# A change to a kernel

A Trainium2 kernel in Tile. Each change is traced through the code before it is run; then its result is given, and at the end why.

## The inputs

From the reference program:

~~~python
D_MODEL = 1024
BATCH = 1
SEQ = 1024
DEPTH = 1
HEAD_DIM = 64
POOL_WIDTH = D_MODEL // 4
POOL_WINDOWS = (2, 4, 8, 16)
POOL_GROUPS = len(POOL_WINDOWS)
POOL_GROUP_DIM = POOL_WIDTH // POOL_GROUPS
ATTN_WIDTH = D_MODEL - POOL_WIDTH
ATTN_HEADS = ATTN_WIDTH // HEAD_DIM
DILATION_CFG = ((128, 1), (512, 4), (2048, 16))
N_DIL = len(DILATION_CFG)
HEADS_PER_DIL = ATTN_HEADS // N_DIL
ATTN_OUT_WIDTH = HEADS_PER_DIL * HEAD_DIM
IN_PROJ_WIDTH = POOL_WIDTH + 3 * ATTN_WIDTH
OUT_PROJ_WIDTH = POOL_WIDTH + ATTN_OUT_WIDTH
ROT_DIM = HEAD_DIM // 4
ROPE_THETA = 500000.0
D_FF = 11 * D_MODEL // 4
CONV_WIDTH = 3
BLOCK = 128
NORM_EPS = 1e-6
N_MOD = 6
kernel_name = "hybrid_pool_dilated_attn_convffn_block"
_drawn_inputs = setup_inputs
def setup_inputs(seed: int = 0) -> dict:
    key = jax.random.key(seed)
    ks = jax.random.split(key, 20)
    f32 = jnp.float32
    nrm = lambda k, shape, s: jax.random.normal(k, shape, f32) * s
    L = DEPTH
    return {
        "x": nrm(ks[0], (BATCH, SEQ, D_MODEL), 1.0),
        "c": nrm(ks[1], (BATCH, D_MODEL), 1.0),
        "positions": jnp.broadcast_to(jnp.arange(SEQ, dtype=jnp.int32), (BATCH, SEQ)),
        "w_ada": nrm(ks[2], (L, D_MODEL, N_MOD * D_MODEL), D_MODEL ** -0.5),
        "b_ada": nrm(ks[3], (L, N_MOD * D_MODEL), 0.02),
        "g_pre_mix": 1.0 + nrm(ks[4], (L, D_MODEL), 0.05),
        "g_post_mix": 1.0 + nrm(ks[5], (L, D_MODEL), 0.05),
        "g_pre_ffn": 1.0 + nrm(ks[6], (L, D_MODEL), 0.05),
        "g_post_ffn": 1.0 + nrm(ks[7], (L, D_MODEL), 0.05),
        "w_in": nrm(ks[8], (L, D_MODEL, IN_PROJ_WIDTH), D_MODEL ** -0.5),
        "w_pool": nrm(ks[9], (L, POOL_GROUPS, POOL_GROUP_DIM, POOL_GROUP_DIM), POOL_GROUP_DIM ** -0.5),
        "b_pool": nrm(ks[10], (L, POOL_GROUPS, POOL_GROUP_DIM), 0.02),
        "pool_scale": 1.0 + nrm(ks[11], (L, POOL_WIDTH), 0.05),
        "w_out": nrm(ks[12], (L, OUT_PROJ_WIDTH, D_MODEL), OUT_PROJ_WIDTH ** -0.5),
        "w_up": nrm(ks[13], (L, D_MODEL, 2 * D_FF), D_MODEL ** -0.5),
        "conv_w": nrm(ks[14], (L, CONV_WIDTH, D_FF), CONV_WIDTH ** -0.5),
        "conv_b": nrm(ks[15], (L, D_FF), 0.02),
        "w_down": nrm(ks[16], (L, D_FF, D_MODEL), D_FF ** -0.5),
    }
def setup_inputs(seed=0):
    import zlib
    import numpy as np
    out = dict(_drawn_inputs(seed))
    spreads = {}
    factors = {'b_pool': 5.37, 'conv_b': 7.711}
    for name, (base, spread) in spreads.items():
        noise = np.random.default_rng([zlib.crc32(name.encode()), seed]).standard_normal(out[name].shape)
        drawn = base * np.exp(spread * noise) if base else spread * noise
        out[name] = __import__('jax').numpy.asarray(drawn.astype(out[name].dtype))
    for name, factor in factors.items():
        out[name] = (out[name] * factor).astype(out[name].dtype)
    return out
~~~

## The kernel

This version passes the check below. Parts that the changes do not touch are left out, as marked.

~~~python
from contextlib import ExitStack
import numpy as np
import concourse.bass as bass
import concourse.tile as tile
from concourse import mybir
from concourse._compat import with_exitstack
F32 = mybir.dt.float32
F32R = mybir.dt.float32r
I32 = mybir.dt.int32
AF = mybir.ActivationFunctionType
ALU = mybir.AluOpType
P = 128
S = 1024
D = 1024
NT = S // P
NK = D // P
DFF = 2816
NC_FF = DFF // P
EPS = 1e-6
NEG = -1e30
HD = 64
# ... lines 22 to 25 left out
def _two_pi_parts():
    rest, parts = 2.0 * np.pi, []
    for _ in range(4):
        e = np.floor(np.log2(rest)) - 7
        c = np.floor(rest / 2.0**e) * 2.0**e
        parts.append(float(c))
        rest -= c
    parts.append(float(np.float32(rest)))
    return parts
COLS = {}
def _layout():
    at = 0
    for name, n in (
        ("g_pre_mix", 8), ("g_post_mix", 8), ("g_pre_ffn", 8), ("g_post_ffn", 8), ("b_ada", 48), ("c", 8),
        ("b_pool", 2), ("pool_scale", 2), ("conv_b", NC_FF), ("conv_w0", NC_FF), ("conv_w1", NC_FF),
        ("conv_w2", NC_FF), ("freq", 8),
# ... lines 42 to 53 left out
NCONST = _const_layout()
LAST_X = (8, 6)
TURN_AT = ((5, 4, 0, 0), (6, 2, 0, 1), (6, 7, 1, 0), (7, 2, 1, 1), (8, 3, 2, 0), (8, 7, 2, 1), (9, 7, 3, 0), (10, 3, 3, 1))
START = "a0 x0 i0 x1 x2 x3 x4 x5 w0 a1 w1 a2 a3 w2 a4 a5 w3 a6 a7 x6 x7 m0"
WARM = (5, 5, 5)
NB = 2
NRM = 6
RT = 3
SPL = 3
MU = 2
LAG_0 = 8
ON_ACT = ((4, 0), (6, 1))
MSPL = 6
# ... lines 67 to 75 stand in the diff
SLOTS = ((2, 3), (4, 5), (0, 1), (6, 7))
LAG_QK, LAG_T, LAG_PV, LAG_AT, LAG_S, LAG_K, GAP = 9, 7, 4, 11, 16, 4, 4
@with_exitstack
def block_kernel(ctx: ExitStack, tc: tile.TileContext, x, pos, cols, rows, consts, w_ada_a, w_ada_b, w_in_u,
# ... lines 80 to 91 stand in the diff
        return PS[:, b, :] if n is None else PS[:, b, :n]
    def copy(eng, o, i):
        if eng is nc.scalar:
            nc.scalar.activation(o, i, AF.Copy)
        else:
            eng.tensor_copy(o, i)
    cst = cp.tile([P, NCONST], F32, name="cst")
    col = cp.tile([P, NCOL], F32, name="col")
    posi = cp.tile([P, NT], I32, name="posi")
    nc.sync.dma_start(col, cols)
    nc.sync.dma_start(posi, pos)
    early = CONST["band"][0]
    def cs(name):
        return cst[:, CONST[name][0]:CONST[name][1]]
    def cl(name, j=None):
        a, b = COLS[name]
        return col[:, a:b] if j is None else col[:, a + j:a + j + 1]
    ident, band, pairs = cs("ident"), cs("band"), cs("pairs")
    one = cp.tile([P, 1], F32, name="one")
    nc.vector.memset(one, 1.0)
    onesr = cp.tile([P, P], F32R, name="onesr")
    nc.vector.tensor_copy(onesr, one.to_broadcast([P, P]))
    ones = onesr.bitcast(F32)
    epst = cp.tile([P, 1], F32, name="epst")
    nc.vector.memset(epst, EPS)
    def root(ssq, n=1, scale=1.0 / D):
        sd = sp.tile([P, n], F32, name="sd", tag="sm_sd")
        nc.scalar.activation(sd, ssq, AF.Sqrt, bias=epst, scale=scale)
        return sd
    def newton(sd, mean, n=1):
        r0 = sp.tile([P, n], F32, name="r0", tag="sm_r0")
        nc.vector.reciprocal(r0, sd)
        v = sp.tile([P, n], F32, name="v", tag="sm_v")
        mean(v)
        for i in range(n):
            c = slice(i, i + 1)
            nc.vector.tensor_scalar(v[:, c], v[:, c], r0[:, c], r0[:, c], op0=ALU.mult, op1=ALU.mult)
        nc.vector.tensor_scalar(v, v, -0.5, 1.5, op0=ALU.mult, op1=ALU.add)
        return r0, v
    def rsqrt_parts(ssq, sd, n=1):
        return newton(sd, lambda v: nc.vector.tensor_scalar(v, ssq, 1.0 / D, EPS, op0=ALU.mult, op1=ALU.add), n)
# ... lines 133 to 135 left out
    def split(raw, wh, wl, hi_eng=None, lo_eng=None):
        copy(hi_eng or nc.scalar, wh, raw)
        (lo_eng or nc.vector).tensor_tensor(wl, raw, wh.bitcast(F32), ALU.subtract)
    def load_raw(src, n):
        raw = rp.tile([P, n], F32, name="raw", tag="raw")
        nc.sync.dma_start(raw, src)
        return raw
    def load_piece(src, n, lo_eng=None):
        raw = load_raw(src, n)
        wh = wp.tile([P, n], F32R, name="wh", tag="wh")
        wl = wp.tile([P, n], F32R, name="wl", tag="wl")
        split(raw, wh, wl, lo_eng=lo_eng)
        return wh, wl
    xv = x.rearrange("(t p) d -> p t d", p=P)
    def wide(name):
        parts = [r2.tile([P, 2, D], F32, name=f"{name}0", tag="r2a"), r2.tile([P, 2, D], F32, name=f"{name}1", tag="r2b"),
                 r2.tile([P, 4, D], F32, name=f"{name}2", tag="r2c")]
# ... lines 153 to 155 left out
    nc.scalar.activation(cact, cl("c"), AF.Silu)
# ... lines 157 to 167 left out
    hh = r1.tile([P, NK, S], F32R, name="hh", tag="ra")
    hl_ = [r1.tile([P, n, S], F32R, name="hl", tag=t) for n, t in ((4, "rb0"), (2, "rb1"), (2, "rb2"))]
# ... lines 170 to 174 left out
    def proj_mm(o, t, ws, k):
        wh, wl = ws[k // 2]
        c0 = (k % 2) * 384
        a, b = hh[:, k, t * P:(t + 1) * P], hl[k][:, t * P:(t + 1) * P]
        nc.tensor.matmul(o, a, wh[:, c0:c0 + 384], start=k == 0, stop=False)
        nc.tensor.matmul(o, a, wl[:, c0:c0 + 384], start=False, stop=False)
        nc.tensor.matmul(o, b, wh[:, c0:c0 + 384], start=False, stop=k == 7)
    NS = 6
    ET = mybir.EngineType
# ... lines 184 to 188 left out
    def angles():
        nc.vector.tensor_copy(posf, posi)
        nc.vector.tensor_tensor(ang, posf[:, :, None].to_broadcast([P, NT, 8]),
                                cl("freq")[:, None, :].to_broadcast([P, NT, 8]), ALU.mult)
        nc.vector.tensor_scalar(turns, ang, INV_2PI, MAGIC, op0=ALU.mult, op1=ALU.add)
        nc.vector.tensor_scalar(turns, turns, MAGIC, None, op0=ALU.subtract)
        for part in _two_pi_parts():
            nc.vector.scalar_tensor_tensor(ang, turns, -part, ang, op0=ALU.mult, op1=ALU.add)
        nc.vector.tensor_scalar(ang, ang, 3.1415925, -3.1415925, op0=ALU.min, op1=ALU.max)
        nc.scalar.activation(sin, ang, AF.Sin)
        nc.scalar.activation(cos, ang, AF.Sin, scale=0.5)
        nc.vector.tensor_mul(cos, cos, cos)
        nc.vector.tensor_scalar(cos, cos, -2.0, 1.0, op0=ALU.mult, op1=ALU.add)
    inner = ExitStack()
    bq = inner.enter_context(tc.tile_pool(name="bq", bufs=1))
    uscr = [None] + [tc.dram_tile([S, 2 * UW], F32, name=f"uscr{g}") for g in (1, 2)]
    vscr = [None] + [tc.dram_tile([S, P], F32, name=f"vscr{g}") for g in (1, 2)]
# ... lines 206 to 212 left out
    def evac(un, t, b):
        m, j = divmod(t, 2)
        if m not in un.qs:
            un.qs[m] = bq.tile([P, 2, 256], F32, name="qs", tag="qs", bufs=2)
        nc.scalar.activation(un.qs[m][:, j], PS[:, b, 0:256], AF.Copy)
        if un.g == 0:
            nc.vector.tensor_copy(un.V[:, t], PS[:, b, 256:384])
            return
        vs = bq.tile([P, P], F32, name="vs", tag="vs", bufs=3)
        nc.vector.tensor_copy(vs, PS[:, b, 256:384])
        if un.g == 1:
            dst = vscr[1].rearrange("(r n i) c -> n i r c", r=4, n=2)[t // 4, 32 * (t % 4):32 * (t % 4) + 32]
        else:
            dst = vscr[2].rearrange("(r i) c -> i r c", r=16)[8 * t:8 * t + 8]
        nc.sync.dma_start(dst, vs)
    def rope(un, m):
        q4 = un.qs[m].rearrange("p t (a d) -> p t a d", d=HD)
        t1, t2 = q4[:, :, :, 0:8], q4[:, :, :, 8:16]
        cb = cos[:, 2 * m:2 * m + 2, None, :].to_broadcast([P, 2, 4, 8])
        sb = sin[:, 2 * m:2 * m + 2, None, :].to_broadcast([P, 2, 4, 8])
        tm = bq.tile([P, 4, 2, 4, 8], F32, name="tm", tag="tm", bufs=2)
        nc.vector.tensor_mul(tm[:, 0], t1, cb)
        nc.vector.tensor_mul(tm[:, 1], t2, sb)
        nc.vector.tensor_mul(tm[:, 2], t2, cb)
        nc.vector.tensor_mul(tm[:, 3], t1, sb)
        nc.vector.tensor_sub(t1, tm[:, 0], tm[:, 1])
        nc.vector.tensor_add(t2, tm[:, 2], tm[:, 3])
    un = Unit(0, None)
    with tc.tile_pool(name="st", bufs=2) as st:
        wa, raws = [], []
        def load(what, i):
            if what == "x":
                nc.sync.dma_start(xt[i], xv[:, i])
            elif what == "i":
                nc.sync.dma_start(cst[:, :early], consts[:, :early])
            elif what == "m":
                nc.sync.dma_start(cst[:, early:], consts[:, early:])
            elif what == "w":
                raws.append(load_raw(w_in_u[0, :, 2 * i:2 * i + 2, :], 768))
            else:
                w = st.tile([P, 8, 256], F32, name="wa", tag="wa", bufs=3)
                nc.sync.dma_start(w, w_ada_a[i])
                wa.append(w)
# ... lines 256 to 261 left out
        def norm_b(t, n=1):
            r0, v = rsqrt_parts(ssq[:, t:t + n], roots[t], n)
            for i in range(n):
                if (t, i) in ON_ACT:
                    nc.vector.tensor_scalar_mul(v[:, i:i + 1], v[:, i:i + 1], r0[:, i:i + 1])
                    nc.scalar.activation(xt[t + i], xt[t + i], AF.Copy, scale=v[:, i:i + 1])
                else:
                    nc.vector.tensor_scalar(xt[t + i], xt[t + i], r0[:, i:i + 1], v[:, i:i + 1], op0=ALU.mult,
                                            op1=ALU.mult)
        def mods(kc, part):
# ... lines 272 to 275 left out
                accs[kc] = st.tile([P, 2, 256], F32, name="acc", tag="acc", bufs=2)
                for i in range(2):
                    nc.vector.tensor_scalar_mul(accs[kc][:, i], w[:, 4 * i], cact[:, 4 * i:4 * i + 1])
            for j in ((1,), (2, 3))[part]:
                for i in range(2):
                    kb = 4 * i + j
# ... lines 282 to 306 left out
        def h_rest(g):
            h32 = st.tile([P, 8, 256], F32, name="wa", tag="wa", bufs=3)[:, 0:4]
            for i in range(4):
                k = 4 * g + i
                nc.scalar.activation(h32[:, i], PS[:, 6 + i // 2, (i % 2) * 256:(i % 2) * 256 + 256], AF.Identity,
                                     bias=bcol[:, k:k + 1], scale=acol[:, k:k + 1])
# ... lines 313 to 319 left out
        def piece(j):
            wh = wp.tile([P, 768], F32R, name="wh", tag="wh")
            wl = wp.tile([P, 768], F32R, name="wl", tag="wl")
            split(raws[j], wh, wl)
            ws.append((wh, wl))
        def proj(kc, part, ts_=range(NS)):
            wh, wl = ws[kc // 2]
# ... lines 327 to 334 left out
        def h_chunk(kc):
            h32 = st.tile([P, NS * P], F32, name="h32", tag="h32")
            nc.scalar.activation(h32, PS[:, 6:8, :].rearrange("p a b -> p (a b)")[:, 0:NS * P], AF.Identity,
                                 bias=bcol[:, kc:kc + 1], scale=acol[:, kc:kc + 1])
# ... lines 339 to 408 left out
    def mod_acc(s, hf):
        acc = cp.tile([P, 512], F32, name="macc", tag="macc")
        for kb in range(8):
            raw = mr[0].tile([P, 512], F32, name="mraw", tag="mraw", bufs=2)
# ... lines 413 to 418 left out
    def mod_row(s, brow, grow, o, mb, hf, later):
        acc = mod_acc(s, hf)
        sl = slice(hf * 512, (hf + 1) * 512)
        parts = []
        def parted():
            for name in ("mah", "mal"):
                parts.append(mr[0].tile([P, 512], F32R, name=name, tag="mraw", bufs=2))
# ... lines 426 to 435 left out
    def mod_col(s, mb, hf, use, later):
        acc = mod_acc(s, hf)
# ... lines 438 to 448 left out
    PAD = 16
# ... lines 450 to 455 left out
        def after(self, lag, fn, ok=None):
# ... lines 457 to 474 left out
    def y_part(t, hf, i):
        pb, c = y_bank(t), ORDER[i]
        wh, wl = wo[c]
        sl = slice(hf * 512, (hf + 1) * 512)
# ... lines 479 to 482 left out
    with tc.tile_pool(name="bp", bufs=1) as bp, tc.manual_schedule(engines={ET.PE}):
# ... lines 484 to 544 left out
        def score(un, b):
# ... lines 546 to 550 left out
            pm = bp.tile([P, 2, 256], F32, name="pm", tag="pm", bufs=2)
            U = bp.tile([P, 2, UW], F32, name="U", tag="U" if g else "U0", bufs=4)
            for h in range(2):
                hs = slice(64 * h, 64 * h + 64)
                nc.tensor.matmul(PS[:, 2 + h, 0:nk * P], qT[hs, b * P:(b + 1) * P], kT[hs, k0 * P:(b + 1) * P],
                                 start=True, stop=True)
            for h in range(2):
                nc.vector.tensor_tensor_reduce(out=pm[:, h, 0:nk * P], in0=PS[:, 2 + h, 0:nk * P], in1=mask,
                                               op0=ALU.add, op1=ALU.max, scale=1.0, scalar=-3e38,
                                               accum_out=U[:, h, HD:HD + 1])
            nm = bp.tile([P, 2], F32, name="nm", tag="nm", bufs=2)
            nc.vector.tensor_scalar_mul(nm, U[:, :, HD], -0.125)
            for h in range(2):
                nc.scalar.activation(pm[:, h, 0:nk * P], pm[:, h, 0:nk * P], AF.Exp, bias=nm[:, h:h + 1],
                                     scale=0.125, accum_out=U[:, h, HD + 1:HD + 2])
# ... lines 566 to 568 left out
        def turn_p(un, b, pm, U, nk, k0):
            tbk = tbank()
            for h in range(2):
                for kb in range(nk):
                    i = h * nk + kb
                    nc.tensor.transpose(PS[:, tbk, i * P:(i + 1) * P], pm[:, h, kb * P:(kb + 1) * P], ident)
            pt = bp.tile([P, 512], F32, name="pt", tag="pt", bufs=2)
            copy(nc.scalar if b % 2 else nc.vector, pt[:, 0:2 * nk * P], bank(tbk, 2 * nk * P))
            Q.after(LAG_PV, lambda: weigh(un, b, pt, U, nk, k0))
        def weigh(un, b, pt, U, nk, k0):
            g = un.g
            for h in range(2):
                for kb in range(nk):
                    i = h * nk + kb
                    nc.tensor.matmul(PS[:, 6, h * HD:(h + 1) * HD], pt[:, i * P:(i + 1) * P],
                                     un.V[:, k0 + kb, h * HD:(h + 1) * HD], start=kb == 0, stop=kb == nk - 1)
            copy(nc.vector if b % 2 else nc.scalar, U[:, :, 0:HD], bank(6, P).rearrange("p (h d) -> p h d", h=2))
# ... lines 586 to 593 left out
        def merge(pr, b, U):
            us = [U]
            for g in (1, 2):
                R = bp.tile([P, 2, UW], F32, name="R", tag=f"R{g}", bufs=2)
                nc.sync.dma_start(R.rearrange("p h c -> p (h c)"), uscr[g][b * P:(b + 1) * P])
                us.append(R)
            sm = bp.tile([P, 3, 2], F32, name="sm", tag="sm", bufs=2)
            mx = bp.tile([P, 2], F32, name="mx", tag="mx", bufs=2)
# ... lines 602 to 605 left out
            nc.scalar.activation(sm, sm, AF.Exp, scale=0.125)
            dn = bp.tile([P, 4, 2], F32, name="dn", tag="dn", bufs=2)
# ... lines 608 to 612 left out
            nc.vector.tensor_mul(sm, sm, dn[:, 3:4].to_broadcast([P, 3, 2]))
            at = bp.tile([P, 2, HD], F32, name="at", tag="at", bufs=2)
            for h in range(2):
                nc.vector.tensor_scalar_mul(at[:, h], us[1][:, h, 0:HD], sm[:, 1, h:h + 1])
                for g in (2, 0):
                    nc.vector.scalar_tensor_tensor(at[:, h], us[g][:, h, 0:HD], sm[:, g, h:h + 1], at[:, h],
                                                   op0=ALU.mult, op1=ALU.add)
            Q.after(LAG_AT, lambda: turn_a(pr, b, at))
        def turn_a(pr, b, at):
            tbk = tbank()
            nc.tensor.transpose(bank(tbk, P), at.rearrange("p h d -> p (h d)"), ident)
            ch, cw = cat[2 + pr]
            sl = slice(b * P, (b + 1) * P)
            nc.scalar.activation(ch[:, sl], bank(tbk, P), AF.Copy)
            nc.vector.tensor_tensor(cw[:, sl], bank(tbk, P), ch[:, sl].bitcast(F32), ALU.subtract)
        wpd = bp.tile([P, 2, P], F32, name="wpd", tag="wpd")
        bps = bp.tile([P, 2], F32, name="bps", tag="bps")
        def pool_setup():
# ... lines 631 to 634 left out
            nc.vector.tensor_mul(bps, cl("b_pool"), cl("pool_scale"))
        def pool(c, w, u, lag):
            wh, wl = w
            nc.vector.memset(u[:, 0:PAD], 0.0)
            for hf in range(2):
                o = bank(hf)
                for k in range(NK):
                    a, b = hh[:, k, hf * 512:(hf + 1) * 512], hl[k][:, hf * 512:(hf + 1) * 512]
                    ks = slice(k * P, (k + 1) * P)
                    nc.tensor.matmul(o, wh[:, ks], a, start=k == 0, stop=False)
                    nc.tensor.matmul(o, wh[:, ks], b, start=False, stop=False)
                    nc.tensor.matmul(o, wl[:, ks], a, start=False, stop=k == 7)
                    Q.tick()
                nc.scalar.activation(u[:, PAD + hf * 512:PAD + (hf + 1) * 512], o, AF.Copy)
            sa = rp.tile([P, PAD + S], F32, name="sa", tag="raw")
            sb = rp.tile([P, PAD + S], F32, name="sb", tag="raw")
            nc.vector.memset(sa[:, 0:PAD], 0.0)
            nc.vector.memset(sb[:, 0:PAD], 0.0)
            src, dst = u, sa
            steps = 2 if c == 0 else 4
            for s in range(steps):
                prt = slice(64 if s == steps - 1 else 0, P)
                sh = 1 << s
                if s == steps - 1:
                    nc.scalar.activation(dst[0:64, PAD:], src[0:64, PAD:], AF.Copy)
                nc.vector.tensor_add(dst[prt, PAD:], src[prt, PAD:], src[prt, PAD - sh:PAD + S - sh])
                src, dst = dst, (sb if dst is sa else sa)
            iw = cs("invw")[:, c:c + 1]
            invn = cst[:, CONST["invn"][0] + 16 * c:CONST["invn"][0] + 16 * c + 16]
            nc.vector.scalar_tensor_tensor(dst[:, PAD + 16:], src[:, PAD + 16:], iw, u[:, PAD + 16:], op0=ALU.mult,
                                           op1=ALU.subtract)
            nc.vector.tensor_mul(dst[:, PAD:PAD + 16], src[:, PAD:PAD + 16], invn)
            nc.vector.tensor_sub(dst[:, PAD:PAD + 16], dst[:, PAD:PAD + 16], u[:, PAD:PAD + 16])
            ch = r2.tile([P, 2, S], F32R, name=f"cat{c}", tag="r2a" if c else "r2b")
# ... lines 669 to 671 left out
        def pool_mix(c, u, mix, hf):
            sl = slice(PAD + hf * 512, PAD + (hf + 1) * 512)
            nc.tensor.matmul(bank(7), wpd[:, c], mix[:, sl], start=True, stop=True)
            nc.scalar.activation(u[:, sl], bank(7), AF.Identity, bias=bps[:, c:c + 1], scale=cl("pool_scale", c))
            split(u[:, sl], *[x[:, hf * 512:(hf + 1) * 512] for x in cat[c]])
        prev = None
        for ui in range(5):
# ... lines 679 to 683 left out
            if ui == 1:
                catB = r2.tile([P, 2, 2, S], F32R, name="catB", tag="r2c")
# ... lines 686 to 689 left out
            if MU <= ui <= MU + 2:
                for hf in range(2):
                    due = Q.slot + MLAG[hf]
                    later = lambda f, ahead=False, due=due: Q.at(due - MSPL * ahead, f)
                    if ui > MU:
                        mod_col(ui - MU, 7, hf, fin_shift if ui == MU + 1 else fin_scale, later)
                    elif hf:
# ... lines 697 to 705 left out
        pool(1, wps[0], r2.tile([P, PAD + S], F32, name="u1", tag="r2b"), 14)
        wps.append(load_piece(w_in_p[0], 1024))
# ... lines 708 to 710 left out
        pool(0, wps[1], bp.tile([P, PAD + S], F32, name="u0", tag="V", bufs=2), 12)
        for t in range(3):
            if t == 2:
                tb[0] = 6
            for i in range(3):
                for hf in range(2):
                    y_part(t, hf, i)
                    Q.tick()
        Q.run(True)
    inner.close()
    half = [P, 4, S // 2]
    a1 = r1.tile([P, 2, 2, 4, S // 2], F32R, name="a1", tag="ra")
    raw_a = r1.tile([P, 2, 4, S // 2], F32, name="raw_a", tag="rb0")
    a22, a11 = raw_a[:, 0], raw_a[:, 1]
    a21, a12 = (r1.tile(half, F32, name="raw_b", tag=f"rb{i}") for i in (1, 2))
# ... lines 726 to 731 stand in the diff
    if True:
        ep = mid.enter_context(tc.tile_pool(name="ep", bufs=1))
        st8 = [{} for _ in range(NT)]
        def y_mm(t, lo, hi):
            for n in range(lo, hi):
                y_part(t, n % 2, n // 2)
        def y_stats(t):
            d = st8[t]
            yv = PS[:, y_bank(t):y_bank(t) + 2, :].rearrange("p a b -> p (a b)")
            d["xr"] = ep.tile([P, D], F32, name="xr", tag="xr", bufs=6)
            nc.sync.dma_start(d["xr"], xv[:, t])
            d["x1"] = ep.tile([P, D], F32, name="x1", tag="x1", bufs=2)
            d["q"] = ep.tile([P, 4], F32, name="q1", tag="q1", bufs=3)
            junk = ep.tile([P, D], F32, name="junk", tag="junk")
            nc.scalar.activation(junk, yv, AF.Square, accum_out=d["q"][:, 0:1])
            d["sd"] = root(d["q"][:, 0:1])
        def y_norm(t):
# ... lines 749 to 752 left out
            nc.vector.scalar_tensor_tensor(d["x1"], yv, d["q"][:, 1:2], gtg, op0=ALU.mult, op1=ALU.mult)
            nc.vector.tensor_add(d["x1"], d["x1"], d["xr"])
            nc.sync.dma_start(x1v[:, t], d["x1"])
        def x_stats(t):
            d = st8[t]
            junk = ep.tile([P, D], F32, name="junk", tag="junk")
            nc.scalar.activation(junk, d["x1"], AF.Square, accum_out=d["q"][:, 2:3])
            d["sd"] = root(d["q"][:, 2:3])
        def x_norm(t):
            d = st8[t]
            r0, v = rsqrt_parts(d["q"][:, 2:3], d["sd"])
            nc.vector.tensor_scalar(d["xr"], d["x1"], r0, v, op0=ALU.mult, op1=ALU.mult)
# ... lines 765 to 771 left out
        def h_split(m, r):
            cols = slice((m % 2) * 256, (m % 2) * 256 + 256)
            dst = (a11, a12, a21, a22)[2 * (m // 2) + r][:, :, cols]
            for i in range(4):
                k = 4 * r + i
                nc.scalar.activation(dst[:, i], PS[:, 6 + i // 2, (i % 2) * 256:(i % 2) * 256 + 256], AF.Identity,
                                     bias=bcol2[:, k:k + 1], scale=acol2[:, k:k + 1])
            if m < 2:
                _, h, l = A["11" if r == 0 else "12"][0]
                split(dst, h[:, :, cols], l[:, :, cols])
        lo_t, hi_t, all_t = slice(0, 256), slice(256, 512), slice(0, 512)
        SRC = {"22": a22, "s2": a11, "s3": a21, "s4": a12}
        def parts(name, cols):
            for k, h, l in A[name]:
                split(SRC[name][:, k:k + h.shape[1], cols], h[:, :, cols], l[:, :, cols])
        def side(name, k):
            for k0, h, l in reversed(A[name]):
                if k >= k0:
                    return h[:, k - k0], l[:, k - k0]
# ... lines 791 to 802 stand in the diff
        def up_load(c):
            wu[c] = load_piece(w_up[c, :, 0:2], 1024)
        TURNS = {(t, n): (m, r) for t, n, m, r in TURN_AT}
        up_load(0)
        up_load(1)
        with tc.manual_schedule(engines={ET.PE, ET.Activation, ET.DVE, ET.Pool}):
            def slot(key):
                if key in TURNS:
                    x_turn(*TURNS[key])
                    h_split(*TURNS[key])
            def step(t):
                y_stats(t)
# ... lines 815 to 819 left out
            root(cat[0][0][:, S - 1:S].bitcast(F32), scale=0.0)
            for t in range(3):
                y_mm(t, 6, 8)
                step(t)
            for t in range(3, NT):
                for n in range(8):
                    slot((t, n))
                    y_mm(t, n, n + 1)
                step(t)
            for c in range(AHEAD + 1):
                if c + 2 <= AHEAD:
                    up_load(c + 2)
# ... lines 832 to 838 stand in the diff
                        x_stats(NT - 1)
                        x_norm(NT - 1)
                        s1 = r2.tile([P, 2] + half[1:], F32R, name="s1", tag="r2c")
                        A["s1"] = [(0, s1[:, 0], s1[:, 1])]
                        SRC["s1"] = r2.tile(half, F32, name="s1t", tag="r2a")
                        pairs_of("s2")
                    wh, wl = (x[:, n * P:(n + 1) * P] for x in wu[c])
                    ah, al = side("11" if n < 4 else "12", n % 4)
                    o = bank(SLOTS[c][n // 4])
                    nc.tensor.matmul(o, wh, ah, start=n % 4 == 0, stop=False)
                    nc.tensor.matmul(o, wh, al, start=False, stop=False)
                    nc.tensor.matmul(o, wl, ah, start=False, stop=n % 4 == 3)
            mid.close()
            fp = ctx.enter_context(tc.tile_pool(name="fp", bufs=1))
            p0 = fp.tile([P, 4, 512], F32R, name="p0")
            raws = [rp.tile([P, 2, 512], F32, name="raws", tag="raw") for _ in range(2)]
            rb4 = fp.tile(half, F32, name="rb4")
            cv = fp.tile([P, S], F32, name="cv")
            VV = fp.tile([P, 2, S], F32, name="VV")
            GG = fp.tile([P, 2, S], F32, name="GG")
            q2 = fp.tile([P, 8, 8], F32, name="q2")
            raw4 = [fp.tile(half, F32, name="ra4"), rb4]
            t2r = cp.tile([P, 512], F32, name="t2r", tag="macc")
            UU = cp.tile([P, 2, 512], F32, name="UU", tag="gtg")
            nc.sync.dma_start(raw4[0], w_up[0])
            raws = pool_r = [t[:, i] for t in raws for i in range(2)]
            at = {"p": 0, "r": 0}
            b11, b21, b12, b22 = (raw4[0][:, i] for i in range(4))
            W, TR = {}, {}
            def start_sum(n, o, a, b):
                TR[n, 0] = o
                nc.vector.tensor_tensor(o, a, b, ALU.add)
            def start_piece(n, src):
                W[n, 0] = new_piece()
                split(src, *W[n, 0])
            def first(c):
                if c >= NC_FF:
                    return
                a, b = (bank(x) for x in SLOTS[c % 4])
                copy(nc.scalar, UU[:, c % 2], a)
                nc.vector.tensor_add(GG[:, c % 2, 0:512], UU[:, c % 2], b)
            ring = [(p0[:, 2 * i], p0[:, 2 * i + 1]) for i in range(2)]
            def extend(of, key, new):
                k = at[key] % len(of)
                of[:] = new + of[k:] + of[:k]
                at[key] = 0
# ... lines 885 to 924 stand in the diff
        def load4(c):
            if c < NC_FF:
# ... lines 927 to 933 stand in the diff
                if c:
                    total("t4", c - 1, t2r, raw4[(c - 1) % 2][:, 1])
                if c:
                    load4(c + 1)
                total("t1", c, b11, b12)
                key, src = "t1", TR["t1", c]
            elif n == 6:
                total("t2", c, TR["t1", c], b22)
                key, src = "t2", t2r
            elif n in (1, 2):
                W[n, c] = fetch(w_up[c, :, n - 1])
                return
            elif n == 3:
                key, src = 3, b22
            elif n == 7:
                total("t3", c, b12, b22)
                key, src = "t3", TR["t3", c]
            else:
                if c == NC_FF - 1:
                    total("t4", c, t2r, b21)
# ... lines 954 to 1035 stand in the diff
                for ks in [(0, 1)] + [(k,) for k in range(2, NC_FF - ENDS)] + [tuple(range(NC_FF - ENDS, NC_FF))]:
                    out.append((p, ks))
            return out
# ... lines 1039 to 1075 stand in the diff
            for i, k in enumerate(ks):
                (gh, gl), (wh, wl) = DW[p, k][0], DW[p, k][1 + hf]
                s, e = first and i == 0, last and i == len(ks) - 1
# ... lines 1079 to 1084 stand in the diff
            junk = cv[:, sl]
            nc.scalar.activation(junk, o, AF.Square, accum_out=d["q"][:, hf:hf + 1])
            nc.vector.tensor_mul(d["yg"][:, sl], o, gtf[:, sl])
        def y_end(d, t):
            q = d["q"]
            nc.vector.tensor_scalar(q[:, 2:3], q[:, 0:1], 1.0 / D, EPS, op0=ALU.mult, op1=ALU.add)
            sd = sp.tile([P, 1], F32, name="sd", tag="sm_sd")
            nc.scalar.activation(sd, q[:, 1:2], AF.Sqrt, bias=q[:, 2:3], scale=1.0 / D)
            r0, v = newton(sd, lambda v: nc.vector.tensor_scalar(v, q[:, 1:2], 1.0 / D, q[:, 2:3], op0=ALU.mult,
                                                                 op1=ALU.add))
            nc.vector.tensor_scalar_mul(q[:, 3:4], v, r0)
            for hf in range(2):
                sl = slice(hf * 512, (hf + 1) * 512)
# ... lines 1098 to 1104 stand in the diff
            done += len(ks)
            if len(ks) == 1:
                for t in range(4):
                    for hf in range(2):
                        down(p, t, hf, ks, False, False)
                continue
            for t in range(4):
                d = {}
                if ks[0]:
                    T = 4 * p + t
                    d["xr"] = raw4[1][:, 2 * (T % 2):2 * (T % 2) + 2].rearrange("p a b -> p (a b)")
                    nc.sync.dma_start(d["xr"], x1v[:, T])
                    d["q"] = q2[:, T]
                    d["yg"] = GG[:, T % 2]
                for hf in range(2):
                    down(p, t, hf, ks, ks[0] == 0, ks[0] > 0)
                    if ks[0]:
                        y_half(d, t, hf)
                if ks[0]:
                    y_end(d, T)
def _host(inputs):
# ... lines 1126 to 1129 left out
    cols = np.concatenate(
        [chunks(f["g_pre_mix"][0]), chunks(f["g_post_mix"][0]), chunks(f["g_pre_ffn"][0]), chunks(f["g_post_ffn"][0]),
         chunks(f["b_ada"][0]), chunks(f["c"][0]), chunks(f["b_pool"][0].reshape(-1)), chunks(f["pool_scale"][0]),
         chunks(f["conv_b"][0]), chunks(f["conv_w"][0, 0]), chunks(f["conv_w"][0, 1]), chunks(f["conv_w"][0, 2]),
         np.broadcast_to(freq, (P, 8))],
        axis=1)
    rows = np.concatenate([f["b_ada"][0].reshape(6, D), f["g_post_mix"], f["g_post_ffn"]], axis=0)
# ... lines 1137 to 1155 left out
    w_up = f["w_up"][0].reshape(2, 4, P, 2, NC_FF, P).transpose(4, 2, 3, 0, 1, 5).reshape(NC_FF, P, 4, 512)
    return {
        "x": f["x"][0], "pos": f["positions"][0].reshape(NT, P).T, "cols": cols, "rows": rows, "consts": consts,
        "w_ada_a": w_ada_a, "w_ada_b": w_ada_b, "w_in_u": w_in_u, "w_in_p": w_in_p,
        "w_pool": f["w_pool"][0].reshape(2, P, 64), "w_out": f["w_out"][0].reshape(4, P, 1024), "w_up": w_up,
        "w_down": f["w_down"][0].reshape(NC_FF, P, 1024),
    }
def kernel(**inputs):
# ... lines 1164 to 1167 left out
    for name, a in _host(inputs).items():
        a = np.ascontiguousarray(a)
        arrays[f"in_{name}_dram"] = a
        args.append(nc.dram_tensor(f"in_{name}_dram", a.shape, mybir.dt.from_np(a.dtype), kind="ExternalInput").ap())
    args.append(nc.dram_tensor("out_0_dram", (1, S, D), F32, kind="ExternalOutput").ap()[0])
# ... lines 1173 to 1176 left out
~~~

## The check

Each version is built for the chip and then run in the instruction-level simulator with its race detector on. The run must end, and the outputs must be finite and agree with the reference within bounds. A version can fail by a data race, a semaphore race, a deadlock, NaN or inf, wrong values, a read of memory that it has not written, or a refusal by the build. The simulator fills memory that was never written with NaN and refuses most reads of bytes that still belong to an earlier tile. Tile gives a tile its slot at its first write; tiles of one tag take their slots in the order in which the code first writes them, while other ready work may be reordered; a deadlock over slots is found when the kernel is built. The race detector takes semaphore waits and drains, with what follows from them, as order. Queue order serves between TensorE's matmuls and transposes, except in the row-tile case below; on another engine it does not order a compute instruction's write after an earlier compute instruction's read, whatever the distance. It also counts as data races, when nothing orders them, two engines on one PSUM bank and 32-partition quadrant, reads included; two matmuls from different row tiles of one tiling mode into one bank and quadrant; and two Pool instructions in which different Q7 cores both read or both write the same 16 partitions, the cores being counted from each operand's start partition. A wait on an engine's compute instruction covers its earlier compute instructions. Most reads of SBUF or PSUM bytes last written under another tensor's name are refused, padding included.

## Change 1, to the kernel above

~~~diff
--- before.py
+++ after.py
@@ -67,9 +67,7 @@
 MLAG = (20, 48)
 SPACE = 3
 AHEAD = 3
-GATE_AT = 16
-SKIP = (0, 7, 14)
-LAST_4 = 0
+LAST_4 = 5
 ENDS = 4
 LEAD = 6
 RAWS = 4
@@ -80,12 +78,12 @@
                  w_in_p, w_pool, w_out, w_up, w_down, out):
     nc = tc.nc
     cp = ctx.enter_context(tc.tile_pool(name="cp", bufs=1))
-    sp = ctx.enter_context(tc.tile_pool(name="sp", bufs=2))
-    rp = ctx.enter_context(tc.tile_pool(name="rp", bufs=2))
     r1 = ctx.enter_context(tc.tile_pool(name="r1", bufs=1))
     mr = [None]
     r2 = ctx.enter_context(tc.tile_pool(name="r2", bufs=1))
+    sp = ctx.enter_context(tc.tile_pool(name="sp", bufs=2))
     wp = ctx.enter_context(tc.tile_pool(name="wp", bufs=6))
+    rp = ctx.enter_context(tc.tile_pool(name="rp", bufs=2))
     pp = ctx.enter_context(tc.tile_pool(name="pp", bufs=1, space=bass.MemoryType.PSUM))
     PS = pp.tile([P, 8, 512], F32, name="PS")
     def bank(b, n=None):
@@ -726,6 +724,8 @@
     A = {n: [(0, a1[:, i, 0], a1[:, i, 1])] for i, n in enumerate(("11", "12"))}
     def f32(x):
         return x.bitcast(F32)
+    gscr = tc.dram_tile([NC_FF, P, S], F32, name="gscr")
+    gtf_d = tc.dram_tile([1, D], F32, name="gtf_d")
     x1d = tc.dram_tile([S, D], F32, name="x1d")
     x1v = x1d.rearrange("(t p) d -> p t d", p=P)
     mid = ExitStack()
@@ -791,12 +791,14 @@
         def pairs_of(name):
             tiles = [[wp.tile([P, 2, 512], F32R, name=name + x, tag="w" + x) for x in "hl"] for _ in range(2)]
             A[name] = [(2 * i, *t) for i, t in enumerate(tiles)]
-        def sums(cols):
-            m11, m12, m21, m22, m1 = (x[:, :, cols] for x in (a11, a12, a21, a22, SRC["s1"]))
+        def first_sums(cols):
+            m11, m21, m22, m1 = (x[:, :, cols] for x in (a11, a21, a22, SRC["s1"]))
             nc.vector.tensor_sub(m1, m22, m21)
             nc.vector.tensor_sub(m21, m11, m21)
+        def sum2(cols):
+            m11, m1 = a11[:, :, cols], SRC["s1"][:, :, cols]
             nc.vector.scalar_tensor_tensor(m11, m1, -1.0, m11, op0=ALU.mult, op1=ALU.subtract)
-            return m11, m12
+            return m11, a12[:, :, cols]
         def sum4(m11, m12):
             nc.vector.scalar_tensor_tensor(m12, m11, -1.0, m12, op0=ALU.mult, op1=ALU.subtract)
         wu = {}
@@ -832,7 +834,8 @@
                 for n in range(8):
                     slot((8 + c, n))
                     if (8 + c, n) == TURN_AT[-2][:2]:
-                        sum4(*sums(lo_t))
+                        first_sums(lo_t)
+                        late = [sum2(lo_t)]
                         parts("s1", lo_t)
                         parts("s2", lo_t)
                     if (8 + c, n) == LAST_X:
@@ -885,40 +888,85 @@
             def new_piece():
                 at["p"] += 1
                 return ring[(at["p"] - 1) % len(ring)]
-            late = sums(hi_t)
+            USES = {1: ("11", 1, 0), 2: ("12", 2, 1), 3: ("s4", 3, 1), 4: ("22", "t4", 0), 5: ("s1", "t1", 1),
+                    6: ("s2", "t2", 0), 7: ("s3", "t3", 0)}
+            def product(n, c):
+                a, w, b = USES[n]
+                wh, wl = W.pop((w, c))
+                o = bank(LAST_4 if (n, c) == (4, NC_FF - 1) else SLOTS[c % 4][b])
+                for k in range(4):
+                    ks = slice(k * P, (k + 1) * P)
+                    ah, al = side(a, k)
+                    nc.tensor.matmul(o, wh[:, ks], ah, start=k == 0, stop=False)
+                    nc.tensor.matmul(o, wh[:, ks], al, start=False, stop=False)
+                    nc.tensor.matmul(o, wl[:, ks], ah, start=False, stop=k == 3)
+            lo, hi = slice(0, 512), slice(512, 1024)
+            def evac(n, c):
+                a, b = (bank(x) for x in SLOTS[c % 4])
+                u, v = UU[:, c % 2], VV[:, c % 2]
+                if n == 6:
+                    nc.vector.tensor_add(u, u, a)
+                    nc.vector.tensor_add(v[:, hi], u, b)
+                elif n == 3:
+                    nc.vector.tensor_add(v[:, lo], v[:, hi], b)
+                elif n == 7:
+                    nc.vector.tensor_add(u, u, a)
+                    nc.vector.tensor_add(v[:, hi], v[:, hi], a)
+                elif n == 4:
+                    if c == NC_FF - 1:
+                        a = bank(LAST_4)
+                    g = GG[:, c % 2]
+                    nc.vector.tensor_add(g[:, hi], u, a)
+                    nc.scalar.activation(cv, g, AF.Identity, bias=cl("conv_b", c), scale=cl("conv_w2", c))
+                    nc.vector.scalar_tensor_tensor(cv[:, 1:], g[:, :S - 1], cl("conv_w1", c), cv[:, 1:], op0=ALU.mult,
+                                                   op1=ALU.add)
+                    nc.vector.scalar_tensor_tensor(cv[:, 2:], g[:, :S - 2], cl("conv_w0", c), cv[:, 2:], op0=ALU.mult,
+                                                   op1=ALU.add)
+                    nc.scalar.activation(cv, cv, AF.Gelu_apprx_tanh)
+                    nc.vector.scalar_tensor_tensor(cv, cv, -1.0, v, op0=ALU.mult, op1=ALU.mult)
+                    nc.sync.dma_start(gscr[c], cv)
+            first_sums(hi_t)
             parts("s1", hi_t)
             start_sum("t1", raws[0], b11, b12)
             start_piece("t1", raws[0])
+            late.append(sum2(hi_t))
             first(0)
+            product(5, 0)
             parts("s2", hi_t)
             start_sum("t2", t2r, raws[0], b22)
             start_piece("t2", t2r)
-            sum4(*late)
+            product(6, 0)
+            for m in late:
+                sum4(*m)
             pairs_of("s4")
             parts("s4", all_t)
             more = r1.tile(half, F32R, name="more", tag="rb2")
             extend(ring, "p", [(more[:, 2 * i], more[:, 2 * i + 1]) for i in range(2)])
             start_piece(3, b22)
+            evac(6, 0)
+            product(3, 0)
             pairs_of("s3")
             parts("s3", all_t)
             start_sum("t3", raws[1], b12, b22)
             start_piece("t3", raws[1])
+            evac(3, 0)
+            product(7, 0)
             A["22"] = [(0, *(r2.tile(half, F32R, name="b22", tag=t) for t in ("r2a", "r2b")))]
             parts("22", all_t)
+            evac(7, 0)
+            first(1)
             more = r1.tile([P, 8, 512], F32R, name="more", tag="rb0")
             extend(ring, "p", [(more[:, 2 * i], more[:, 2 * i + 1]) for i in range(3)])
             at["r"] = 2
-            gate_w = more[:, 6], more[:, 7]
+            gate_w = [(more[:, 6], more[:, 7])]
             gm_all = r1.tile(half, F32, name="gm", tag="rb1")
             gm = [gm_all[:, i] for i in range(4)]
-    gscr = tc.dram_tile([NC_FF, P, S], F32, name="gscr")
-    gtf_d = tc.dram_tile([1, D], F32, name="gtf_d")
     with tc.manual_schedule(engines={ET.PE}):
         def new_raw():
             at["r"] += 1
             return pool_r[(at["r"] - 1) % len(pool_r)]
-        def fetch(src):
-            r, w = new_raw(), new_piece()
+        def fetch(src, w=None):
+            r, w = new_raw(), w or new_piece()
             nc.sync.dma_start(r, src)
             split(r, *w)
             return w
@@ -927,7 +975,7 @@
                 nc.sync.dma_start(raw4[c % 2], w_up[c])
         def total(n, c, a, b):
             t = TR[n, c] = t2r if n == "t2" else new_raw()
-            nc.gpsimd.tensor_tensor(t, a, b, ALU.add)
+            (nc.vector if n == "t4" and c == 0 or n != "t4" and c == 1 else nc.gpsimd).tensor_tensor(t, a, b, ALU.add)
         def prep(n, c):
             b11, b21, b12, b22 = (raw4[c % 2][:, i] for i in range(4))
             if n == 5:
@@ -954,82 +1002,29 @@
                 key, src = "t4", TR["t4", c]
             W[key, c] = new_piece()
             split(src, *W[key, c])
-        USES = {1: ("11", 1, 0), 2: ("12", 2, 1), 3: ("s4", 3, 1), 4: ("22", "t4", 0), 5: ("s1", "t1", 1),
-                6: ("s2", "t2", 0), 7: ("s3", "t3", 0)}
-        def product(n, c):
-            a, w, b = USES[n]
-            wh, wl = W.pop((w, c))
-            o = bank(LAST_4 if (n, c) == (4, NC_FF - 1) else SLOTS[c % 4][b])
-            for k in range(4):
-                ks = slice(k * P, (k + 1) * P)
-                ah, al = side(a, k)
-                nc.tensor.matmul(o, wh[:, ks], ah, start=k == 0, stop=False)
-                nc.tensor.matmul(o, wh[:, ks], al, start=False, stop=False)
-                nc.tensor.matmul(o, wl[:, ks], ah, start=False, stop=k == 3)
-        lo, hi = slice(0, 512), slice(512, 1024)
-        def evac(n, c):
-            a, b = (bank(x) for x in SLOTS[c % 4])
-            u, v = UU[:, c % 2], VV[:, c % 2]
-            if n == 6:
-                nc.vector.tensor_add(u, u, a)
-                nc.vector.tensor_add(v[:, hi], u, b)
-            elif n == 3:
-                nc.vector.tensor_add(v[:, lo], v[:, hi], b)
-            elif n == 7:
-                nc.vector.tensor_add(u, u, a)
-                nc.vector.tensor_add(v[:, hi], v[:, hi], a)
-            elif n == 4:
-                if c == NC_FF - 1:
-                    a = bank(LAST_4)
-                g = GG[:, c % 2]
-                nc.vector.tensor_add(g[:, hi], u, a)
-                nc.scalar.activation(cv, g, AF.Identity, bias=cl("conv_b", c), scale=cl("conv_w2", c))
-                nc.vector.scalar_tensor_tensor(cv[:, 1:], g[:, :S - 1], cl("conv_w1", c), cv[:, 1:], op0=ALU.mult,
-                                               op1=ALU.add)
-                nc.vector.scalar_tensor_tensor(cv[:, 2:], g[:, :S - 2], cl("conv_w0", c), cv[:, 2:], op0=ALU.mult,
-                                               op1=ALU.add)
-                nc.scalar.activation(cv, cv, AF.Gelu_apprx_tanh)
-                nc.vector.scalar_tensor_tensor(cv, cv, -1.0, v, op0=ALU.mult, op1=ALU.mult)
-                nc.sync.dma_start(gscr[c], cv)
-        steps, done, FIRST = [], AHEAD, {}
+        steps, FIRST = [], {}
         for c in range(NC_FF):
-            one = []
-            if c not in SKIP and done < NC_FF - 1:
-                done += 1
-                one = [done]
-            ahead = [(n, k) for n in (2, 1) for k in one]
-            old = [(4, c - 1)] * (c > 0)
-            if c in SKIP or not ahead:
-                steps += [(5, c), (6, c)] + old + [(3, c), (7, c)]
-            else:
-                steps += [(5, c)] + old + [(6, c)] + ahead + [(3, c), (7, c)]
-            FIRST[len(steps) - 3 + (len(ahead) == 0)] = c + 1
+            ahead = [(n, c + AHEAD) for n in (2, 1)] * (0 < c < NC_FF - AHEAD)
+            steps += [(5, c)] + [(4, c - 1)] * (c > 0) + [(6, c)] + ahead + [(3, c), (7, c)]
+            FIRST[len(steps) - 3] = c + 1
         steps.append((4, NC_FF - 1))
         def gate_acc(hf, kb, c):
-            raw, acc = gm[kb % 2], gm[2]
-            if kb == 0:
-                nc.vector.tensor_copy(gm_all[:, 0:3, 0:1], UU[:, c % 2, None, 0:1].to_broadcast([P, 3, 1]))
+            raw, acc = gm[0], gm[1 + hf]
+            nc.vector.tensor_copy(raw[:, 0:1], UU[:, c % 2, 0:1])
             nc.sync.dma_start(raw, w_ada_b[3, hf, kb])
             if kb == 0:
                 nc.vector.tensor_scalar_mul(acc, raw, cact2[:, 0:1])
             else:
                 nc.vector.scalar_tensor_tensor(acc, raw, cact2[:, kb:kb + 1], acc, op0=ALU.mult, op1=ALU.add)
-        def gate_sum(hf, c):
-            o = bank(SLOTS[(c + 2) % 4][1])
+        def gate_sum(hf):
+            o = bank(pair(0)[hf])
             for i in range(2):
-                nc.tensor.matmul(o, onesr, gate_w[i], start=i == 0, stop=i == 1)
+                nc.tensor.matmul(o, onesr, gate_w[hf][i], start=i == 0, stop=i == 1)
             row, sl = gm[3][0:1], slice(hf * 512, (hf + 1) * 512)
             for i, op in enumerate((ALU.add, ALU.mult)):
-                nc.sync.dma_start(gm[i][0:1], rows[5 + 2 * i:6 + 2 * i, sl])
-                nc.vector.tensor_tensor(row, row if i else o[0:1], gm[i][0:1], op)
+                nc.sync.dma_start(gm[0][0:1], rows[5 + 2 * i:6 + 2 * i, sl])
+                nc.vector.tensor_tensor(row, row if i else o[0:1], gm[0][0:1], op)
             nc.sync.dma_start(gtf_d[:, sl], row)
-        EXTRA = {}
-        for hf, c in ((0, GATE_AT), (1, GATE_AT + 3)):
-            i = steps.index((5, c))
-            EXTRA[i] = [lambda hf=hf, c=c: gate_sum(hf, c)]
-            EXTRA[i - 4] = [lambda: split(gm[2], *gate_w)]
-            for kb in range(8):
-                EXTRA[i - 14 + kb] = [lambda hf=hf, kb=kb, c=c: gate_acc(hf, kb, c)]
         def dn_steps():
             out = []
             for p in range(2):
@@ -1039,37 +1034,13 @@
         dsteps = dn_steps()
         dq = [(p, k) for p, ks in dsteps for k in ks]
         DW = {}
-        def prep_down(i):
+        def prep_down(i, pieces=(None,) * 3):
             if i < len(dq):
                 p, k = dq[i]
-                DW[p, k] = [fetch(gscr[k, :, p * 512:(p + 1) * 512])] + [fetch(w_down[k, :, h * 512:(h + 1) * 512])
-                                                                         for h in range(2)]
-        for i, (n, c) in enumerate(steps):
-            for f in EXTRA.get(i, ()):
-                f()
-            if i == 0:
-                load4(1)
-                for k in range(4, LEAD):
-                    prep(*steps[k])
-            if i + LEAD < len(steps):
-                prep(*steps[i + LEAD])
-            elif (i + LEAD - len(steps)) % 3 == 0:
-                if len(pool_r) == RAWS:
-                    extend(pool_r, "r", [raw4[0][:, j] for j in range(4)])
-                    last = r1.tile([P, 16, 512], F32R, name="last", tag="ra")
-                    extend(ring, "p", [(last[:, 2 * i], last[:, 2 * i + 1]) for i in range(8)])
-                prep_down((i + LEAD - len(steps)) // 3)
-            product(n, c)
-            evac(n, c)
-            first(FIRST.get(i, NC_FF))
-        ready, done = (LEAD + 2) // 3, 0
-        for t in ("r2a", "r2b"):
-            t = r2.tile(half, F32R, name="tail", tag=t)
-            extend(ring, "p", [(t[:, 2 * i], t[:, 2 * i + 1]) for i in range(2)])
-        gtf = VV[:, 0]
-        nc.sync.dma_start(gtf, gtf_d.to_broadcast([P, D]))
+                sources = [gscr[k, :, p * 512:(p + 1) * 512]] + [w_down[k, :, h * 512:(h + 1) * 512] for h in range(2)]
+                DW[p, k] = [fetch(s, w) for s, w in zip(sources, pieces)]
         def pair(t):
-            return SLOTS[(3, 2, 0, 1)[t]]
+            return SLOTS[(2, 3, 0, 1)[t]]
         def down(p, t, hf, ks, first, last):
             o = bank(pair(t)[hf])
             ts_ = slice(t * P, (t + 1) * P)
@@ -1079,6 +1050,51 @@
                 nc.tensor.matmul(o, gh[:, ts_], wh, start=s, stop=False)
                 nc.tensor.matmul(o, gh[:, ts_], wl, start=False, stop=False)
                 nc.tensor.matmul(o, gl[:, ts_], wh, start=False, stop=e)
+        def begin(t):
+            for hf in range(2):
+                down(0, t, hf, (0, 1), True, False)
+        AT_0 = 4
+        load4(1)
+        for i in range(AT_0, AT_0 + LEAD):
+            prep(*steps[i])
+        for i, (n, c) in enumerate(steps):
+            if i < AT_0:
+                continue
+            if i + LEAD < len(steps):
+                prep(*steps[i + LEAD])
+            if (i - 10) % 7 == 0 and (i - 10) // 7 < 16:
+                gate_acc((i - 10) // 56, (i - 10) // 7 % 8, c)
+            if i == len(steps) - 5 or i == len(steps) - 2:
+                prep_down(3 - (i < len(steps) - 2))
+            product(n, c)
+            evac(n, c)
+            first(FIRST.get(i, NC_FF))
+            if (n, c) == (1, NC_FF - 1):
+                last = r1.tile([P, 16, 512], F32R, name="last", tag="ra")
+                own = [(last[:, 2 * k], last[:, 2 * k + 1]) for k in range(8)]
+                extend(ring, "p", [own.pop()])
+                gate_w.append(own.pop())
+                for hf in range(2):
+                    split(gm[1 + hf], *gate_w[hf])
+            if (n, c) in ((1, NC_FF - 1), (3, NC_FF - 4)):
+                prep_down(n // 2, own[3 * (n // 2):][:3])
+            if (n, c) == (4, NC_FF - 4):
+                gate_sum(0)
+                gate_sum(1)
+            if n == 6 and c >= NC_FF - AHEAD:
+                begin(c - NC_FF + AHEAD)
+        begin(3)
+        extend(pool_r, "r", [raw4[0][:, j] for j in range(4)])
+        for t in ("r2a", "r2b"):
+            t = r2.tile(half, F32R, name="tail", tag=t)
+            extend(ring, "p", [(t[:, 2 * i], t[:, 2 * i + 1]) for i in range(2)])
+        for _ in range(6):
+            wh, wl = (wp.tile([P, 2, 512], F32R, name="tail", tag=t) for t in ("wh", "wl"))
+            extend(ring, "p", [(wh[:, i], wl[:, i]) for i in range(2)])
+        extend(ring, "p", own)
+        ready, done = 4, 2
+        gtf = VV[:, 0]
+        nc.sync.dma_start(gtf, gtf_d.to_broadcast([P, D]))
         def y_half(d, t, hf):
             sl = slice(hf * 512, (hf + 1) * 512)
             o = bank(pair(t)[hf])
@@ -1098,7 +1114,7 @@
                 nc.vector.scalar_tensor_tensor(d["yg"][:, sl], d["yg"][:, sl], q[:, 3:4], d["xr"][:, sl], op0=ALU.mult,
                                                op1=ALU.add)
                 nc.sync.dma_start(out[t * P:(t + 1) * P, sl], d["yg"][:, sl])
-        for p, ks in dsteps:
+        for p, ks in dsteps[1:]:
             while ready < done + 6:
                 prep_down(ready)
                 ready += 1
~~~

### Trace

1. The hunks in order.
 - Constants: `LAST_4` goes from 0 to 5; `GATE_AT` and `SKIP` go.
 - Pool creation: `sp` and `rp` are opened later, with the same bufs.
 - `gscr` and `gtf_d` (DRAM) are created earlier.
 - `sums` splits into `first_sums` and `sum2`; `sum4` for the low columns moves past `product(6, 0)`.
 - Chunk 0's products 5, 6, 3, 7 and `first(1)` move into the fully manual block.
 - `fetch` and `prep_down` take optional pieces; `total` sometimes uses VectorE.
 - `steps` is rebuilt; the gate uses `gm[0..3]` and `pair(0)`.
 - `pair` becomes SLOTS[(2,3,0,1)[t]]; `begin(t)` starts the down product early.
 - The tail ring gains six `wp` tile pairs and `own`; `dsteps[1:]` follows.

2. Deferred sums. Does a late `sum4(lo)` read changed data? It reads a11 lo, which `sum2(lo)` leaves as -m1-m11, and a12 lo. `first_sums(hi_t)` and `sum2(hi_t)` touch only columns 256:512. `for m in late: sum4(*m)` precedes `parts("s4", all_t)`, the split that reads a12. The s1t tile (r2a) is not an operand of `sum4`. The next rb2 tile, `more`, is first written by `start_piece(3, b22)`, after a12's last read. The rb0 `more` is written only after `parts("22", all_t)`. The values match the old order.

3. wp slots, bufs 6. wu0..wu3 are written first, then the s2 pair, as `parts("s2", lo_t)` runs at c=1 after `up_load(3)`. s4 takes the slots of wu0 and wu1, s3 those of wu2 and wu3. Their readers are the AHEAD matmuls, earlier in PE order. No wait points forward.

4. Chunk 0, banks (2,3). `first(0)` reads both; product 5 writes 3, product 6 writes 2. `evac(6,0)` does u += bank 2 and v hi = u + bank 3, ahead of `product(3,0)`, which overwrites 3. `evac(3,0)` follows, then product 7 into bank 2 and its evac. Each evacuation is emitted before the next writer of its bank, and every engine's manual order is this code order, so there is no cycle. Each VectorE add has one PSUM input, which is legal.

5. Steps by hand. c=0 gives indices 0..3, all skipped by `AT_0 = 4`, which matches the four products done. c=1 gives (5,1)4, (4,0)5, (6,1)6, (2,4)7, (1,4)8, (3,1)9, (7,1)10. c=18 starts at 123 and has (1,21) at 127. c=19 is 130..134, c=20 135..139, c=21 140..144, and (4,21) is 145, so the length is 146. `ahead` covers chunks 4..21, each once.
 Bank reuse: at c=1, product (2,4) goes to bank 3 and (1,4) to 2, after `evac(4,0)` at 5. `first(2)` at index 8 writes UU[0] and GG[0], last read at index 5. At the end `first(20)` runs at 132 after `evac(4,18)` at 131, and `first(21)` at 137 after 136. Nothing is overwritten early.

6. Piece ring. In the block t1 and t2 use p0; 3 and t3 use rb2. The extension makes [rb0×3, p0×2, rb2×2], seven pieces. `prep` of steps 4..9 takes six; at i=4 the seventh serves step 10. From then on prep(i+6) reuses the piece of i-1, already multiplied. At 127 one piece is added, making eight. At 141, steps 141..145 hold five and `prep_down(2)` takes three: exactly eight. At 144, two plus three are live and three more make eight. Full, without overlap.

7. Raw ring of four. Could `prep_down(0)` at 127 overwrite TR["t1",c] before prep(6,c) reads it? prep(133) = (3,19) has just run and prep(6,19) is past. At 128, prep(134) = (7,19) has split its t3. The next is prep(5,20), which allocates afresh. At 141 no preps remain. For t4 of chunk 0, `total("t4", 0, t2r, raw4[0][:,1])` runs in prep(5,1) before `load4(2)`, and before prep(6,1) rewrites t2r. Values survive.

8. `own`. `last` (tag ra) replaces a1, whose "12" and "11" are last used at 126 and 127; the writes follow. Eight pieces less two pops leave six: [0:3] for dq[0] and [3:6] for dq[1]. They return to the ring only after `begin(3)`. gscr[0] and gscr[1] were stored long before.

9. Gate. `gate_acc` fires at i=10,17,...,115: 16 calls, hf = (i-10)//56, kb 0..7. gm[1] and gm[2] are initialised at kb=0, gm[0] is filled by the DMA. The tag rb1 was a21, last read by `parts("s3")`. The splits at 127 precede `gate_sum` at 131 in banks 0,1: chunk 18's banks, the last of them evacuated in that same iteration. Chunks 19, 20 and 21 hold (6,7), (2,3), (4,5).

10. Early down sums. `begin(0)` at 132 uses (0,1); its start follows the gate's reads of those banks. `begin(1)` at 137 uses (6,7), after (4,19) at 136. `begin(2)` at 142 uses (2,3), after (4,20) at 141. `begin(3)` uses (4,5) after (4,21). With `LAST_4 = 5`, (4,21) writes bank 5, already emptied by `evac(3,21)`, and is read before `begin(3)`. Could a later start destroy these sums? The Trainium skill's PSUM page limits a first matmul's clearing to its own 2 KiB bank, and each sum owns one; no later `product` call lands there, and the later loop for p=0 passes first as False.

11. Tail. The ring is 8+4+12+6 = 30 pieces; `ready < done + 6` keeps 18 live. ready=4 and done=2 agree with dq items 2 and 3 prepared and `dsteps[1:]` starting at k=2. The last group (18..21) needs four items, within six. The six tail pairs replace s2, s3 and s4, last read by products 6, 7 and 3 of chunk 21. They are first written in the reverse of creation, but slots go by first write. gtf = VV[:,0] was last read by `evac(4,20)`. raw4[0] joins the raws after chunk 20.

12. Space. Every tag keeps its size: `last` is 32 KiB like a1, and a tail tile is 4 KiB like the 1024-wide wh. New totals on VectorE or GpSimd are fp32 in SBUF. `w or new_piece()` sees a non-empty tuple or None. `pair` exists before `gate_sum` is called.

13. Weighing. No place fails on the printed lines. The riskiest new access is the early accumulation in banks 0,1 beside chunks still in progress; `if n == 6 and c >= NC_FF - AHEAD` places it after (4, c-1) has emptied those banks. The exactly full eight-piece ring is next, and its count closes. The forecast is a pass, with remaining doubt on slot ordering in the builder.

Verdict before the run: it passes the check (chance of passing: 84 in 100).

### Result

The version passed the check. It also gave the right result on a Trainium2 chip.

## Why change 1 passed

A near version read memory that it had not written, or went out of bounds:

~~~text
RuntimeError: Attempt to read data for sbuf tensor rb4_4771 (id: 736) accessed memory that's potentially conflicting with
  - xr_4338 (line 741, id: 673)
~~~

From that version to this one:

~~~diff
--- before.py
+++ after.py
@@ -1054,6 +1054,6 @@
             for hf in range(2):
                 down(0, t, hf, (0, 1), True, False)
-        begun = []
-        done = AT_0 = 4
+        AT_0 = 4
+        load4(1)
         for i in range(AT_0, AT_0 + LEAD):
             prep(*steps[i])
@@ -1077,6 +1077,6 @@
                 for hf in range(2):
                     split(gm[1 + hf], *gate_w[hf])
-            if (n, c) == (3, NC_FF - 4) or (n, c) == (7, NC_FF - 4):
-                prep_down(n == 7, own[3 * (n == 7):][:3])
+            if (n, c) in ((1, NC_FF - 1), (3, NC_FF - 4)):
+                prep_down(n // 2, own[3 * (n // 2):][:3])
             if (n, c) == (4, NC_FF - 4):
                 gate_sum(0)
~~~

Dropping chunk 0 from the step loop also drops the loop trip that loaded chunk 1's raw weights. The old loop had `if i == 0:` with `load4(1)`. The new loop skips `i < AT_0`, and `prep` calls `load4(c + 1)` only for its own chunk, so starting at (5,1) it would load chunk 2 onward. The standalone `load4(1)` before the priming `prep` calls keeps this right: it fills `raw4[1]`, which is `rb4`, before `prep(5, 1)` takes b11 and b12 from it in `total("t1", c, b11, b12)`.

The near version has `done = AT_0 = 4` and no `load4(1)` there. Its message names a read of `rb4` whose bytes still conflict with `xr`, a tile of the closed `ep` pool. The reader is likely that t1 sum; the message does not print the instruction. The deciding rule, that most reads of bytes that still belong to an earlier tile are refused, comes from the message and the check.

Elsewhere the new overlap closes: `begin(0)` comes at step 132, after `gate_sum` at 131 in banks 0 and 1, and each later pair is evacuated before its `begin`. What the near version would compute on a chip is not run.

The trace in hindsight. The forecast was right. Steps 5, 6, 9 and 10 carry it: recounting gives 146 steps, sixteen gate calls ending at 115, and an exactly full ring of eight pieces at 141 and again at 144. The omission is who fills `raw4[1]` before `prep(5, 1)`: step 7 follows `raw4[0]` and `load4(2)`, but no step names `load4(1)`, the line whose absence broke the near version. The run settles step 13's doubt about slot order in the builder, and the chip run gave the right result.

To carry over. When a software-pipelined loop is made to start at a later step, list every load that the skipped trips or their preparation issued, and find for each buffer the line that now fills it before the first remaining read.
